# A change to a kernel

A Trainium2 kernel in raw Bass. Each change is traced through the code before it is run; then its result is given, and at the end why.

## The inputs

From the reference program:

~~~python
D_MODEL = 1024
BATCH = 1
SEQ = 512
DEPTH = 2
GRID_W = 64
MIX_WIDTH = 2 * D_MODEL
FOURIER_WIDTH = MIX_WIDTH // 2
N_FOURIER_GROUPS = 4
FOURIER_GROUP = FOURIER_WIDTH // N_FOURIER_GROUPS
ATTN_WIDTH = MIX_WIDTH - FOURIER_WIDTH
HEAD_DIM = 128
N_Q_HEADS = ATTN_WIDTH // HEAD_DIM
N_KV_HEADS = 2
Q_PER_KV = N_Q_HEADS // N_KV_HEADS
KV_WIDTH = N_KV_HEADS * HEAD_DIM
Q_BLOCK = 128
ROPE_THETA = 10000.0
ROPE_AXIS_DIM = HEAD_DIM // 2
RNN_WIDTH = MIX_WIDTH
N_RNN_BLOCKS = 16
RNN_BLOCK = RNN_WIDTH // N_RNN_BLOCKS
CONV_WIDTH = 4
CONV_LEFT = 2
RG_LRU_C = 8.0
NORM_EPS = 1e-6
EVEN_IN_WIDTH = 2 * FOURIER_WIDTH + ATTN_WIDTH + 2 * KV_WIDTH + ATTN_WIDTH
EVEN_SPLITS = (FOURIER_WIDTH,
               2 * FOURIER_WIDTH,
               2 * FOURIER_WIDTH + ATTN_WIDTH,
               2 * FOURIER_WIDTH + ATTN_WIDTH + KV_WIDTH,
               2 * FOURIER_WIDTH + ATTN_WIDTH + 2 * KV_WIDTH)
DEPTH_2 = 1
CHUNK = 64
EPS = 1e-6
GDN_HEADS = 8
GDN_DK = 128
def setup_inputs(seed=0):
    out = dict(first_inputs(seed))
    for name, value in second_inputs(seed + 1).items():
        if name != "x":
            out[name + "_2"] = value
    return out
def setup_inputs(seed=0):
    import zlib
    import numpy as np
    out = dict(_drawn_inputs(seed))
    spreads = {}
    factors = {'q_gain': 8.0,
     'k_gain': 4.675,
     'gate_a_b': 8.0,
     'gate_x_b': 5.785,
     'gdn_out_norm_w_2': 3.96,
     'hgrn_out_norm_w_2': 2.722,
     'norm_xattn_w_2': 5.196,
     'norm_mem_w_2': 5.15,
     'router_group_b_2': 64.0,
     'router_expert_b_2': 30.743,
     'final_norm_w_2': 7.628,
     'norm_ffn_w_2': 8.0}
    for name, (base, spread) in spreads.items():
        noise = np.random.default_rng([zlib.crc32(name.encode()), seed]).standard_normal(out[name].shape)
        drawn = base * np.exp(spread * noise) if base else spread * noise
        out[name] = jnp.asarray(drawn.astype(out[name].dtype))
    for name, factor in factors.items():
        out[name] = (out[name] * factor).astype(out[name].dtype)
    return out
~~~

## The kernel

This version passes the check below. Parts that the changes do not touch are left out, as marked.

~~~python
from contextlib import ExitStack
import numpy as np
import concourse.bass as bass
from concourse import mybir
F32 = mybir.dt.float32
F32R = mybir.dt.float32r
I32 = mybir.dt.int32
U32 = mybir.dt.uint32
ACT = mybir.ActivationFunctionType
ALU = mybir.AluOpType
AX = mybir.AxisListType
P = 128
SEQ = 512
NT = SEQ // P
D = 1024
KD = D // P
# ... lines 17 to 34 left out
NE = NG * EPG
FF = 512
BLK = 64
NRB = SEQ // BLK
OVER = 2 * SEQ // BLK - 1
BLOCKS = NE + OVER
RAW = 4
# ... lines 42 to 87 left out
def build(nc, io):
    ctx = ExitStack()
    sems = {}
    REUSED = {
# ... lines 92 to 148 left out
        "e_in4": ("x_in3", 80),
# ... lines 150 to 156 left out
        "hnT_dve": ("rg_prod", RB),
        "rt_pe": ("ab_done", 2),
        "hnT_pe": ("g_kvT", 2 * HEADS),
        "rt_taken": ("g_ready", 1),
        "rt_exp": ("l2_inv", 2),
        "y_zero": ("par_in", 16 * 11),
        "pair_T": ("y_odd", KD),
        "pair_turned": ("qkT_done", 3 * NT),
        "pair_S": ("qkT_act", 2 * NT),
        "pair_sum": ("rp_hi", RB // 4),
        "pair_added": ("rp_lo", RB // 4),
        "over_in": ("resid_back", 16),
        "over_added": ("g_M32", 2 * HEADS),
        "rt_act": ("ab_act", 2),
        "summed": ("g_kv", 2 * HEADS),
        "g_intra": ("rg_a", 2 * RB),
        "g_decT": ("conv2_base", 3 * HEADS),
        "g_DT": ("conv_base", RB),
        "cum_out": ("rg_sqrt", 2 * RB // BATCH),
        "cum_saved": ("x_in1", 16),
        "cum_back": ("x_in2", 16),
        "l2_saved": ("x_in3", 16),
        "l2_back": ("x_in0", 16),
    }
    def after(name, n):
        return sem(name), (REUSED[name][1] + n if name in REUSED else n)
    def sem(name):
        if name in REUSED:
            name = REUSED[name][0]
        if name not in sems:
            sems[name] = ctx.enter_context(nc.semaphore(name))
        return sems[name]
    BASE = 16512
    cursor = [BASE]
    def place(name, shape, dtype=F32):
        n = int(np.prod(shape[1:])) * 4
        t = nc.alloc_sbuf_tensor_at(name, shape, dtype, offset=cursor[0])
        cursor[0] += (n + 31) // 32 * 32
        return t
    raw = [place(f"raw{s}", [P, 4, 512]) for s in range(RAW)]
    w_hi, w_lo = [], []
    for s in range(SPL):
        w_hi.append(place(f"w_hi{s}", [P, 4, 512], F32R))
        w_lo.append(place(f"w_lo{s}", [P, 4, 512], F32R))
    REG = 16384
    regions = cursor[0]
    cursor[0] += 8 * REG
    def view(name, region, shape, dtype=F32, at=0):
        return nc.alloc_sbuf_tensor_at(name, shape, dtype, offset=regions + region * REG + at)
    masks = place("masks", [P, 11, P])
    ident, m_le, m_gt, m_addT, m_addS = (masks[:, k] for k in range(5))
    m_level = [masks[:, 5, 0:HF], masks[:, 5, HF:], masks[:, 6, 0:HF]]
    ident_half = masks[:, 6, HF:]
    m_hgrn, m_before, ones, iota = (masks[:, k] for k in (7, 8, 9, 10))
    rope_at = cursor[0]
    rope = place("rope", [P, 2, NT, HD])
    par = place("par", [P, 104 + 128 + 96])
    PAR1, PAR2 = 104, 104 + 128
    small = place("small", [P, 784])
    mark_a = place("mark_a", [P, 8])
    mark_d = place("mark_d", [P, 2])
    tokid = place("tokid", [P, NT])
    zeros = place("zeros", [P, D // 4])
    assert cursor[0] <= 229344, cursor[0]
    psum = [ctx.enter_context(nc.psum_tensor(f"bank{b}", [P, 512], F32)) for b in range(8)]
    def dram(name, shape):
        return nc.dram_tensor(name, shape, F32, kind="Internal").ap()
    h_dram = dram("h_dram", [SEQ, D])
    hT_dram = nc.dram_tensor("hT_dram", [P, KD, SEQ], F32R, kind="Internal").ap()
    hn_dram = dram("hn_dram", [2 * SEQ + 1, D])
    r_dram = dram("r_dram", [SEQ, D])
    y_dram = dram("y_dram", [2 * SEQ + 1, D])
    y_over = dram("y_over", [2 * SEQ + 1, D])
    l2_dram = dram("l2_dram", [2, HEADS, SEQ])
    cum_dram = dram("cum_dram", [NT * HEADS, P])
    units, panels = [], []
    split_of = []
    def unit(src):
        u = dict(src=src, split=len(split_of), n=len(units))
        split_of.append(u["n"])
        units.append(u)
# ... lines 238 to 241 left out
    def panel(srcs, evac, nj=4):
# ... lines 243 to 246 left out
        p = dict(units=[u["split"] for u in us], evac=evac, nj=nj, done=done_total[0], at=evac_total[evac],
# ... lines 248 to 255 left out
    def two_panels(firsts, lasts, evac):
# ... lines 257 to 262 left out
        for x, (head, end) in enumerate(zip(us, ends)):
            order = [SIDE_BY_SIDE.index((x, j)) + 1 for j in range(NT)]
            panels.append(dict(units=[u["split"] for u in head + [end]], evac=evac, nj=4,
# ... lines 266 to 272 left out
    def wcol(w, c0, k0=0, rows=D):
        return [w[k:k + 512, c0:c0 + 512].rearrange("(k p) n -> p k n", p=P) for k in range(k0, k0 + rows, 512)]
# ... lines 275 to 284 left out
    pn["even_out"] = [panel(wcol(even_out, c, rows=2 * D), "D") for c in (0, 512)]
# ... lines 286 to 289 left out
    oo = [wcol(odd_out, c, rows=RNN) for c in (0, 512)]
    pn["odd_out"] = two_panels([oo[0][:3], oo[1][:3]], [oo[0][3], oo[1][3]], "D")
    TALL = pn["xr"][0]
    OUT0 = panels[pn["odd_out"][0]]["units"][0]
# ... lines 294 to 335 left out
    probs += [nc.alloc_sbuf_tensor_at(f"probs{2 + b}", [P, SEQ], F32, offset=rope_at + 2048 * b) for b in range(2)]
# ... lines 337 to 357 left out
    gs = [[view(f"gs{e}_{k}", r, [P, 2, P], at=at + 1024 * k) for k in range(8)] for e, (r, at) in enumerate(g_at)]
    nm16 = [view(f"nm16_{e}", r, [P, 2, 2, HF], at=at + 3072) for e, (r, at) in enumerate(g_at)]
    below = [view(f"below_{e}", r, [P, 2, 2, HF], at=at + 4096) for e, (r, at) in enumerate(g_at)]
    nm2 = [view(f"nm2_{e}", r, [P, 2, 2, HF], at=at + 5120) for e, (r, at) in enumerate(g_at)]
    g_R = [view(f"g_R_{e}", r, [P, 2, HF], at=at + 6144) for e, (r, at) in enumerate(g_at)]
    g_kS = [view(f"g_kS_{e}", r, [P, 2, P], at=at + 3072) for e, (r, at) in enumerate(g_at)]
    g_vB = [view(f"g_vB_{e}", r, [P, 2, P], at=at + 1024) for e, (r, at) in enumerate(g_at)]
# ... lines 365 to 386 left out
    xv = view("xv", 4, [P, MEM // P, D], at=8192)
    xpT = [view(f"xpT{b}", 7, [P, MEM // P, SEQ], at=4096 * b) for b in range(2)]
    xprobs = [view(f"xprobs{b}", 7, [P, MEM], at=8192 + 1024 * b) for b in range(4)]
    xo_hi, xo_lo = view("xo_hi", 5, [P, KD, SEQ], F32R), view("xo_lo", 6, [P, KD, SEQ], F32R)
    scan_mask = nc.alloc_sbuf_tensor_at("scan_mask", [P, SEQ], F32, offset=rope_at)
    out_norm = nc.alloc_sbuf_tensor_at("out_norm", [P, 2, HD], F32, offset=rope_at + 2048)
    gdn_par = nc.alloc_sbuf_tensor_at("gdn_par", [P, 2, HEADS], F32, offset=rope_at + 3072)
    hnT = view("hnT", 4, [P, KD, SEQ])
    ffn_gain = view("ffn_gain", 7, [P, D])
    w_router = view("w_router", 7, [P, KD, NG + NE], at=4096)
    b_router = view("b_router", 7, [P, NG + NE], at=8192)
    at6 = [0]
    def scratch(name, shape, dtype=F32):
        t = view(name, 6, shape, dtype, at=8192 + at6[0])
        at6[0] += (int(np.prod(shape[1:])) * 4 + 31) // 32 * 32
        assert at6[0] <= 8192
        return t
    logits = scratch("logits", [P, NT, NG + NE])
    hot_g = scratch("hot_g", [P, NT, NG])
    chosen = scratch("chosen", [P, NT, EPG])
    hot_e = scratch("hot_e", [P, 2, NT, EPG])
    experts = scratch("experts", [P, 2, NT, NE])
    both = scratch("both", [P, NT, NE])
    before = scratch("before", [P, NT + 1, NE])
    steps = scratch("steps", [P, 2, NRB - 1])
    pick = scratch("pick", [P, 2, NT * NE])
    iota_neg = scratch("iota_neg", [P, EPG])
    over_e = scratch("over_e", [P, OVER * NE])
    over_n = scratch("over_n", [P, OVER])
    per_e = [scratch(f"per_e{k}", [P, NE]) for k in range(4)]
    per_t = [scratch(f"per_t{k}", [P, 2 * NT]) for k in range(9)]
    weight = scratch("weight", [P, 2, NT])
    NOBODY = 4 * SEQ
    slot_id = scratch("slot_id", [P, 2 * NT])
    row_end = scratch("row_end", [P, 1])
    tok_of = scratch("tok_of", [BLK, BLOCKS + 1], I32)
    over = scratch("over", [P, OVER + 1], I32)
# ... lines 424 to 429 stand in the diff
            m = (len(split_of) + k) % SPL
            e_hi.append(w_hi[m])
            e_lo.append(w_lo[m])
        else:
            r = (1, 3, 4, 7)[k - 2]
            e_hi.append(view(f"e_hi{k}", r, [P, 4, 512], F32R))
            e_lo.append(view(f"e_lo{k}", r, [P, 4, 512], F32R, at=8192))
    xg = view("xg", 5, [BLK, D])
    bT = view("bT", 5, [P, KD, 2, BLK], F32R, at=4096)
    g_rows, u_rows = (view(n, 5, [P, FF // P, P], at=at) for n, at in (("g_rows", 8192), ("u_rows", 10240)))
    fold = view("fold", 5, [P, BLK], at=12288)
    silu_g, act_h = view("silu_g", 5, [P, FF // P, BLK], at=12544), view("act_h", 5, [P, FF // P, BLK], at=13568)
    aT_hi, aT_lo = view("aT_hi", 6, [P, FF // P, BLK], F32R), view("aT_lo", 6, [P, FF // P, BLK], F32R, at=2048)
    y_rows = view("y_rows", 6, [BLK, D], at=4096)
    PAIR = NE - 2
    y_pair = view("y_pair", 5, [P, D], at=8192)
    pair_of = [scratch(f"pair_of{k}", [P, 2 * NT, 2]) for k in range(2)]
    pair_T, pair_S = (masks[:, k:k + 4].rearrange("p k n -> p (k n)") for k in (1, 5))
    pair_bank = ((0, 1), (2, 4), (5, 6), (3, 7))
    picked = [eraw[t][:].rearrange("p (a b) n -> p a (b n)", a=2) for t in range(NT)]
    last_gain = nc.alloc_sbuf_tensor_at("last_gain", [P, D], F32, offset=rope_at)
    G_EVEN, G_ODD, G_MIX, G_X, G_MEM, CONV_B, LB, LAM = 0, 8, 16, 24, 32, 40, 56, 72
    CONV_W, GATE_AB, GATE_XB, CONV2 = PAR1, PAR1 + 64, PAR1 + 96, PAR2
    SS, RS, DECAY, HALF, LBC, OML, ST, SUMS = 0, 4, 8, 40, 72, 80, 96, 136
    T0, T1, T2, T3 = 200, 232, 264, 296
    ABC, GG, BETA, NBETA, CUM, ECUM, EREST, SB, ELAST, PICK, DEC8 = 328, 392, 424, 456, 488, 520, 552, 584, 616, 648, 712
    qk_gain = small[:, ABC:ABC + 2 * HD].rearrange("p (k d) -> p k d", d=HD)
    def col(c, n=1):
        return small[:, c:c + n]
    def pcol(c, n=1):
        return par[:, c:c + n]
    def f32(ap):
        return ap.bitcast(F32)
    class Chain:
        def __init__(self, eng, name):
            self.eng, self.sem, self.n = eng, sem(name), 0
# ... lines 466 to 481 left out
    for k in range(RAW):
        slot = (len(units) + k) % RAW
        REUSED[f"e_in{k}"] = (f"raw_in{slot}", 16 * len(range(slot, len(units), RAW)))
    unit_free = {u["split"]: u["free"] for u in units}
    apart = {panels[pn["qkv2"][0]]["units"][0]: (view("w_hi_apart", 4, [P, 4, 512], F32R), view("w_lo_apart", 4, [P, 4, 512], F32R, at=8192))}
# ... lines 487 to 493 left out
    r = f = 0
    for name, tiles, features in (("even", NT, KD), ("odd", NT, KD), ("final", NT, 0), ("mix", NT, KD), ("mem", MEM // P, KD),
                                  ("x", NT, KD), ("ffn", NT, 0), ("last", NT, 0)):
        rows_at[name], feat_at[name] = r, f
        r, f = r + tiles, f + features
    def at_row(name, t):
        if name == "final":
            return rows_at["final"] + 2 * t + 1
        if name == "mix":
            return rows_at["final"] + 2 * t + 2
        return rows_at[name] + t + 1
    def norm_bank(name, f):
        base = 4 * (pn[{"even": "f_in", "odd": "xr", "mix": "qkv2", "mem": "xk", "x": "xq"}[name]][0] % 2)
        if name == "mem":
            return psum[base + f // 2][:, (f % 2) * MEM:(f % 2) * MEM + MEM]
        return psum[(base + f) % 8][:]
    def together(eng, k):
        eng.wait_ge(sem("act_stage"), k)
        eng.wait_ge(sem("dve_stage"), k)
    block = ctx.enter_context(nc.Block())
    @block.sync
    def _(sp):
        x_rows = io["x"][0].rearrange("(t p) d -> p t d", p=P)
        def x_tiles(ts):
            for t in ts:
                sp.dma_start(resid[:, t], x_rows[:, t]).then_inc(sem(f"x_in{t}"), 16)
        sp.dma_start(ident, io["c_masks"][0]).then_inc(sem("first_in"), 16)
        sp.dma_start(prow[G_EVEN:G_EVEN + KD, 0], io["even_norm"][0].rearrange("(r p) -> r p", p=P)).then_inc(sem("first_in"), 16)
        x_tiles((0, 1))
        for u in units:
            n, s = u["n"], u["n"] % RAW
            if n == 1:
                x_tiles((2, 3))
            if n >= RAW:
                sp.wait_ge(sem("lo_done"), units[n - RAW]["split"] + 1)
            dst = raw[s][:]
# ... lines 530 to 554 stand in the diff
        fetch(1, 1, DN)
        fetch(2, 2, GU)
        with sp.Fori(2, NE - 1) as e:
            fetch(e + 1, e + 1, GU)
            fetch(e, e, DN)
        fetch(NE - 1, NE - 1, DN)
        together(sp, 23)
        sp.wait_ge(sem("y_saved"), 16 * PAIR)
        sp.wait_ge(sem("gu_lo"), 4 * NE)
        for t in range(NT):
            sp.dma_start(picked[t], y_dram[0:2 * SEQ].rearrange("(a t p) d -> p t a d", p=P, t=NT)[:, t]).then_inc(sem(f"picked{t}"), 16)
        n_over = sp.value_load(over[0:1, OVER:OVER + 1], min_val=0, max_val=OVER)
        with sp.If(n_over > 0):
            sp.wait_ge(*after("pair_added", 2 * NT))
            with sp.Fori(NE, BLOCKS) as b:
                e = sp.value_load(over[0:1, bass.ds(b - NE, 1)], min_val=0, max_val=NE - 1)
                fetch(b, e, GU)
                fetch(b, e, DN, d_done=2)
            sp.wait_ge(sem("y_saved"), 16 * (BLOCKS - 2))
            for t in range(NT):
                sp.dma_start(picked[t], y_over[0:2 * SEQ].rearrange("(a t p) d -> p t a d", p=P, t=NT)[:, t]).then_inc(sem("over_in"), 16)
        out = io["out"][0].rearrange("(t p) d -> p t d", p=P)
        for t in range(NT):
            sp.wait_ge(sem("norm_rows"), at_row("last", t))
            sp.dma_start(out[:, t], resid[:, t]).then_inc(sem("out_saved"), 16)
        sp.wait_ge(*after("out_saved", 16 * NT))
    def raw_arrived(eng, n):
        eng.wait_ge(sem(f"raw_in{n % RAW}"), 16 * (n // RAW + 1))
    @block.gpsimd
    def _(pool):
        def load(dst, src, name):
            pool.dma_start(dst, src).then_inc(sem(name), 16)
        def rows(r, k, src):
            n = src.shape[0]
            load(prow[r:r + n, k], src, "par_in")
        def vec(a):
            return a.rearrange("(r p) -> r p", p=P)
        rows(G_ODD, 0, vec(io["odd_norm"][0]))
        rows(G_MIX, 0, vec(io["norm_mix_w_2"][0]))
        rows(G_X, 0, vec(io["norm_xattn_w_2"][0]))
        rows(G_MEM, 0, vec(io["norm_mem_w_2"][0]))
        rows(CONV_B, 0, vec(io["conv_b"][0]))
        rows(LB, 0, io["hgrn_lb_2"].rearrange("l (r p) -> (l r) p", p=P))
        rows(LAM, 0, io["rglru_lambda"][0].rearrange("l (r p) -> (l r) p", p=P))
        rows(0, 1, io["conv_w"][0].rearrange("l (r p) -> (l r) p", p=P))
        rows(64, 1, io["gate_a_b"][0].rearrange("l r p -> (l r) p"))
        rows(96, 1, io["gate_x_b"][0].rearrange("l r p -> (l r) p"))
        rows(0, 2, io["conv_w_2"][0].rearrange("l (r p) -> (l r) p", p=P))
# ... lines 603 to 626 left out
        def gate_weights(blk):
            for g, w in enumerate(("gate_a_w", "gate_x_w")):
# ... lines 629 to 704 left out
        pool.memset(xg[:], 0.0).then_inc(sem("xg_clear"), 1)
        def gather(b):
            if b:
                pool.wait_ge(sem("x_T"), b)
            pool.indirect_dma_start(out=xg[:], out_offset=None, in_=hn_dram,
                                    in_offset=bass.IndirectOffsetOnAxis(ap=tok_of[:, b:b + 1], axis=0),
                                    bounds_check=2 * SEQ, oob_is_err=False).then_inc(sem("x_rows"), 16)
        def scatter(b):
            pool.wait_ge(sem("y_out"), 2 * b + 2)
            pool.indirect_dma_start(out=y_dram if b < NE else y_over, out_offset=bass.IndirectOffsetOnAxis(ap=tok_of[:, b:b + 1], axis=0),
# ... lines 715 to 732 left out
    def _(pe):
# ... lines 734 to 738 left out
        def gemm_unit(p, ui, act_in, feature, ntok=SEQ, js=None):
            pan = panels[p]
            m = pan["units"][ui]
            last_unit = ui == len(pan["units"]) - 1
            if js is None:
                js = range(pan["nj"])
            if 0 in js:
                pe.wait_ge(sem("lo_done"), m + 1)
            wh, wl = split_to(m)
            for j in js:
                for k in range(4):
# ... lines 750 to 759 left out
                    for x, (st, mv) in enumerate(pairs):
# ... lines 761 to 763 left out
            if not last_unit and pan["nj"] - 1 in js:
# ... lines 765 to 769 left out
        def gemm(ps, act_in, feature, ntok=SEQ):
            for p in ps:
                banks_free(p)
                for ui in range(len(panels[p]["units"])):
                    gemm_unit(p, ui, act_in, feature, ntok)
        def turn(name, t, fs):
            pe.wait_ge(sem("norm_rows"), at_row(name, t))
            for f in fs:
                tr = pe.transpose(norm_bank(name, f)[:, t * P:t * P + P], normed[name][:, t, f * P:f * P + P], ident)
                if t == NT - 1:
                    tr.then_inc(sem("norm_T"), 1)
        def norm(name, after_panels=None):
# ... lines 782 to 785 left out
            for half, p in enumerate(after_panels):
# ... lines 787 to 802 left out
        pe.transpose(psum[0][:, 0:KD], prow[0:KD, 0], ident[0:KD, 0:KD]).then_inc(sem("par_T"), 1)
# ... lines 804 to 809 left out
        def channels(g):
# ... lines 811 to 815 left out
            for x, part in enumerate((RE, RE, IM, IM)):
# ... lines 817 to 830 left out
        for k, n in enumerate((104, 128, 96)):
            pe.transpose(psum[5 + k][:, 0:n], prow[0:n, k], ident[0:n, 0:n]).then_inc(sem("par_T"), 1)
# ... lines 833 to 868 left out
        for t in range(NT):
            pe.wait_ge(sem("rope_done"), t + 1)
            for hg in range(3):
# ... lines 872 to 877 left out
                for h in range(4 * hg, min(4 * hg + 4, NQ + NKV)):
                    src = q_tok[:, t, h * HD:h * HD + HD] if h < NQ else kv_tok[:, t, (h - NQ) * HD:(h - NQ + 1) * HD]
                    tr = pe.transpose(qkT_bank(i)[:, (h % 4) * P:(h % 4) * P + P], src, ident)
# ... lines 881 to 911 left out
        for i in range(n_i):
# ... lines 913 to 919 left out
            for k in range(NT):
                tr = pe.transpose(psum[i % 2][:, k * P:k * P + P], probs[i % 4][:, k * P:k * P + P], ident)
            tr.then_inc(sem("at_tr"), 1)
            for j in {n_i - 3: (0, 1), n_i - 2: (2,), n_i - 1: (3,)}.get(i, ()):
                pe.wait_ge(sem("at_exp"), n_i - 3 + j)
                gemm_unit(pn["even_out"][0], 0, mix, False, js=(j,))
# ... lines 926 to 935 left out
        def tall(p, act_in):
            old = panels[p - 2]
            pe.wait_ge(sem("evac_act" if old["evac"] == "A" else "evac_dve"), old["at"] + old["nj"])
            m = panels[p]["units"][0]
            pe.wait_ge(sem("lo_done"), m + 1)
            wh, wl = split_to(m)
            for j in range(2):
                for k in range(KD):
# ... lines 944 to 946 left out
                    for x, (st, mv) in enumerate(((st_h, ah), (st_l, ah), (st_h, al))):
# ... lines 948 to 966 left out
        def rnn_unit(o, u, js=range(NT)):
# ... lines 968 to 974 left out
            m = pan["units"][u]
            pe.wait_ge(sem("rp_lo"), u + 1)
            pe.wait_ge(sem("lo_done"), m + 1)
            wh, wl = split_to(m)
            for j in js:
                c = slice(j * P, j * P + P)
                for k in range(4):
                    ah, al = rp_hi[:, 4 * u + k, c], rp_lo[:, 4 * u + k, c]
                    for x, (st, mv) in enumerate(((ah, wh[:, k]), (ah, wl[:, k]), (al, wh[:, k]))):
# ... lines 984 to 1005 left out
        def decays():
            pe.wait_ge(sem("ab_lo"), 1)
            for k in range(KD):
                ah, al = hT(k)
                for x, (st, mv) in enumerate(((wab_hi[:, k], ah), (wab_lo[:, k], ah), (wab_hi[:, k], al))):
                    mm = pe.matmul(psum[0][0:2 * HEADS], st, mv, start=k == 0 and x == 0, stop=k == KD - 1 and x == 2)
            mm.then_inc(sem("ab_done"), 1)
        def decays_T():
            pe.wait_ge(sem("ab_act"), 1)
            for t in range(NT):
                tr = pe.transpose(psum[1][:, t * 16:t * 16 + 16], ab_rows[:, t * P:t * P + P], ident[0:16, 0:16])
# ... lines 1017 to 1032 left out
        def two(e, b, at, f, inc=None):
# ... lines 1034 to 1037 left out
        def blocks(e, b, at, f, inc=None):
# ... lines 1039 to 1043 left out
        def two_T(e, b, at, f, inc=None):
            for c in range(2):
                mm = pe.transpose(bank(e, b)[:, at + c * P:at + c * P + P], f(c), ident)
# ... lines 1047 to 1061 left out
        def others(n, es):
            for e in es:
                pe.wait_ge(sem("g_M"), 2 * (n + e) + 2)
                blocks(e, 0, 0, lambda c, r: (gs[e][2][r, c, r], ident[r, r]), "g_NT")
# ... lines 1066 to 1072 left out
        for n, p in enumerate(pn["qkv2"]):
# ... lines 1074 to 1101 left out
        for n in range(0, 2 * HEADS, 4):
# ... lines 1103 to 1127 left out
            for lv in range(2):
                for e in EE:
                    pe.wait_ge(sem(("g_R8", "g_J0")[lv]), n + e + 1)
                    pe.wait_ge(sem(("g_M32", "g_M64")[lv]), n + e + 1)
                    blocks(e, 0, 0, lambda c, r: (g_R[e][r, c], ident[r, r]))
# ... lines 1133 to 1138 left out
            for e in EE:
                pe.wait_ge(sem("g_J1"), n + e + 1)
                for c in range(2):
                    pe.matmul(bank(e, 0)[UP, c * HF:c * HF + HF], g_R[e][UP, c], ident[UP, UP], start=True, stop=True)
# ... lines 1143 to 1188 left out
        def branch(b, w_panels):
# ... lines 1190 to 1192 left out
            for half in range(2):
                last = panels[(pn["og_" + b] + gate)[1 + half]]
                pe.wait_ge(sem("evac_act"), last["at"] + last["nj"])
                for t in range(NT):
                    pe.wait_ge(sem("y_rows"), t + 1 + (NT if b == "b" else 0))
                    for f in range(4):
                        c = (4 * half + f) * P
                        tr = pe.transpose(psum[4 * (gate[1 - half] % 2) + f][:, t * P:t * P + P], o[:, t, c:c + P], ident)
# ... lines 1201 to 1216 left out
        for h in range(HEADS):
            pe.wait_ge(*after("h_kd", h + 1))
            for t in range(NT):
                tr = pe.transpose(psum[h][:, t * P:t * P + P], forget[:, h, t * P:t * P + P], ident)
# ... lines 1221 to 1244 left out
        def from_states(t):
            for h in range(HEADS):
# ... lines 1247 to 1250 left out
                for s, r in enumerate(HALVES):
# ... lines 1252 to 1255 left out
        def from_chunks(t):
            for h in range(HEADS):
                bk, cs = out_bank(t, h)
                for s, r in enumerate(HALVES):
# ... lines 1260 to 1286 left out
        for t in range(MEM // P):
            pe.wait_ge(sem("norm_rows"), at_row("mem", t))
            for f in range(KD):
                tr = pe.transpose(norm_bank("mem", f)[:, t * P:t * P + P], mem_xs[:, t, f * P:f * P + P], ident)
# ... lines 1291 to 1337 left out
        for i in range(n_x):
# ... lines 1339 to 1346 left out
            for m in range(MEM // P):
                tr = pe.transpose(psum[i % 2][:, m * P:m * P + P], xprobs[i % 4][:, m * P:m * P + P], ident)
            tr.then_inc(sem("xa_tr"), 1)
            if i % NT == 1 and i >= NT:
                xattend(i // NT - 1)
            for j in {n_x - 3: (0, 1), n_x - 2: (2,), n_x - 1: (3,)}.get(i, ()):
                pe.wait_ge(*after("xa_exp", n_x - 3 + j))
                gemm_unit(pn["xo"][0], 0, attended, False, js=(j,))
        xattend(XH - 1)
        stage(wait=False)
        gemm_unit(pn["xo"][0], 1, attended, False)
        gemm(pn["xo"][1:2], attended, False)
        stage(wait=False)
        first = 4 * (pn["xo"][0] % 2)
        def turn_ffn(t, fs):
            pe.wait_ge(sem("norm_rows"), at_row("ffn", t))
            for f in fs:
                tr = pe.transpose(psum[(first + f) % 8][:, t * P:t * P + P], xs[:, t, f * P:f * P + P], ident)
                if t == NT - 1:
                    tr.then_inc(sem("hnT_pe"), 1)
        for half, p in enumerate(pn["xo"]):
            pe.wait_ge(sem("evac_dve"), panels[p]["at"] + panels[p]["nj"])
            for t in range(NT - 1):
                turn_ffn(t, range(4 * half, 4 * half + 4))
        turn_ffn(NT - 1, range(KD))
        pe.wait_ge(*after("router_in", 16 * 5))
        R = NG + NE
        for k in range(KD):
            pe.wait_ge(*after(("hnT_act", "hnT_dve")[k % 2], k // 2 + 1))
            for t in range(NT):
                mm = pe.matmul(psum[first][:, t * R:t * R + R], hnT[:, k, t * P:t * P + P], w_router[:, k], start=k + t == 0, stop=k + t == KD + NT - 2)
        mm.then_inc(sem("rt_pe"), 1)
        pe.wait_ge(*after("rt_taken", 1))
        pe.matmul(psum[1][:, 0:(NT + 1) * NE], ones, before[:].rearrange("p t e -> p (t e)"), start=True, stop=False)
        pe.matmul(psum[1][:, 0:NT * NE], m_before, both[:].rearrange("p t e -> p (t e)"), start=False, stop=True).then_inc(sem("rt_pe"), 1)
        pe.wait_ge(*after("rt_taken", 2))
        for n in range(2 * NT):
            mm = pe.matmul(psum[3][0:BLK, 0:BLOCKS + 1], hot_r[:, n], hot_b[:, n], start=n == 0, stop=n == 2 * NT - 1)
        mm.then_inc(sem("rt_pe"), 1)
# ... lines 1386 to 1392 stand in the diff
            pe.wait_ge(sem("x_rows"), 16 * b + 16)
        def gate_up(b, first=False, rows_next=True):
            if not first:
                pe.wait_ge(sem("gu_out"), 2 * b)
            for u in range(4):
                if u == 0:
                    pe.wait_ge(sem("x_lo"), b + 1)
                pe.wait_ge(sem("gu_lo"), 4 * b + u + 1)
                for k in range(4):
                    if rows_next and u == 3 and k == 2:
                        rows_there(b + 1)
                    f = 4 * (u % 2) + k
                    rows = bT[:, f].rearrange("p s r -> p (s r)")
                    pe.matmul(psum[u // 2][:], rows, e_hi[u][:, k], start=f == 0, stop=False)
                    mm = pe.matmul(psum[u // 2][:], rows, e_lo[u][:, k], start=False, stop=f == KD - 1)
                mm.then_inc(sem("gu_used"), 1)
        def acts_T(b, first=False):
            pe.wait_ge(sem("gu_out"), 2 * b + 2)
            if not first:
                pe.wait_ge(sem("e_prod"), b)
            for g, rows in enumerate((g_rows, u_rows)):
                for k in range(FF // P):
                    c = (g * (FF // P) + k) * BLK
                    tr = pe.matmul(psum[4][:, c:c + BLK], rows[:, k], fold[:], start=True, stop=True)
            tr.then_inc(sem("h_T"), 1)
        def down_unit(b, u, done=0):
            hi, lo = e_hi[4 + u], e_lo[4 + u]
            pe.wait_ge(sem("d_lo"), 2 * b + (u + 1 - 2 * done))
            for k in (2 * u, 2 * u + 1):
                for half in range(2):
                    out, w = psum[5 + half][0:BLK], 2 * (k % 2) + half
                    pe.matmul(out, aT_hi[:, k], hi[:, w], start=k == 0, stop=False)
                    pe.matmul(out, aT_hi[:, k], lo[:, w], start=False, stop=False)
                    mm = pe.matmul(out, aT_lo[:, k], hi[:, w], start=False, stop=k == 3)
            mm.then_inc(sem("d_used"), 1)
        def down(b, us=range(2), first=False, done=0):
            if 0 in us:
                pe.wait_ge(sem("h_lo"), b + (1 - done))
                if not first:
                    pe.wait_ge(sem("y_out"), 2 * b)
            for u in us:
                down_unit(b, u, done)
        def last_down():
# ... lines 1436 to 1442 stand in the diff
                    if u == 1:
                        mm.then_inc(sem("d_used"), 1)
        def pair_sums():
            pe.wait_ge(sem("gu_out"), 2 * NE)
            for t in range(NT):
                for half in range(2):
                    pe.wait_ge(sem("y_out"), 2 * NE - 1 + (half if t < NT - 1 else 1))
                    pe.matmul(psum[pair_bank[t][half]][:], pair_S[:, t * P:t * P + P], y_pair[:, 512 * half:512 * half + 512],
                              start=True, stop=True).then_inc(sem("pair_sum"), 1)
        rows_there(0)
        rows_T(0)
        gate_up(0, True)
        rows_T(1)
        pe.wait_ge(*after("pair_T", 1))
        for t in range(NT):
            tr = pe.transpose(psum[7][:, t * P:t * P + P], pair_T[:, t * P:t * P + P], ident)
        tr.then_inc(sem("pair_turned"), 1)
        acts_T(0, True)
        gate_up(1)
        rows_T(2)
        down(0, first=True)
        acts_T(1)
        with pe.Fori(2, NE - 1) as e:
            gate_up(e)
            rows_T(e + 1)
            down(e - 1)
            acts_T(e)
        gate_up(NE - 1, rows_next=False)
        down(NE - 2, (0,))
        acts_T(NE - 1)
        down(NE - 2, (1,))
        last_down()
        pair_sums()
        n_over = pe.value_load(over[0:1, OVER:OVER + 1], min_val=0, max_val=OVER)
        with pe.If(n_over > 0):
            pe.wait_ge(*after("pair_added", 2 * NT))
# ... lines 1479 to 1485 stand in the diff
                down(b, done=1)
    @block.scalar
    def _(act):
        stage_n = [0]
        next_hi = [0]
        def stage(wait=True):
            stage_n[0] += 1
            act.activation(mark_a[0:1, 0:1], mark_a[0:1, 1:2], ACT.Copy).then_inc(sem("act_stage"), 1)
            if wait:
                together(act, stage_n[0])
        def hi_to(m_end):
            while next_hi[0] < min(m_end, len(split_of)):
                m = next_hi[0]
                n = split_of[m]
                raw_arrived(act, n)
                if m >= SPL and m not in apart:
                    act.wait_ge(sem(unit_free[m - SPL][0]), unit_free[m - SPL][1])
                act.activation(split_to(m)[0][:], raw[n % RAW][:], ACT.Copy).then_inc(sem("hi_done"), 1)
                next_hi[0] += 1
        def gemm(ps, evac, ahead=SPL):
            for x, p in enumerate(ps):
                m0 = panels[p]["units"][0]
                hi_to(m0 + 2)
                if x and evac:
                    read(ps[x - 1], x - 1, evac)
                hi_to(m0 + len(panels[p]["units"]))
            if ahead:
                hi_to(next_hi[0] + 1)
            if evac:
                read(ps[-1], len(ps) - 1, evac)
            hi_to(panels[ps[-1]]["units"][-1] + 1 + ahead)
        def read(p, x, evac):
            for j in range(panels[p]["nj"]):
                act.wait_ge(sem("panel_done"), panels[p]["done_at"][j])
                ins = evac(x, j, psum[4 * (p % 2) + j])
                if panels[p]["evac"] == "A":
                    ins.then_inc(sem("evac_act"), 1)
        def to(dst, func=ACT.Copy, **kw):
# ... lines 1524 to 1553 left out
        for k, (r, n, c) in enumerate(((KD, 104 - KD, KD), (0, 128, PAR1), (0, 96, PAR2))):
# ... lines 1555 to 1636 left out
        def sigmoids(blk):
            if blk >= BATCH:
                act.wait_ge(sem("rg_prod"), blk - BATCH + 1)
            for d in range(2):
                it = 2 * blk + d
                for g, dst in enumerate((rr, ri)):
# ... lines 1643 to 1665 left out
        first = panels[TALL]["units"][0]
# ... lines 1667 to 1748 left out
        def gbank(e, b, at=0, n=256):
            return psum[2 * e + b][:, at:at + n].rearrange("p (c j) -> p c j", j=P)
        def halves(e, b, at=0, n=P, r=slice(0, P)):
# ... lines 1752 to 1766 left out
        m = panels[pn["qkv2"][0]]["units"][0]
# ... lines 1768 to 1928 left out
        gemm(pn["xk"], lambda x, j, bank: act.activation(xkT[:, 4 * x + j], bank[:, 0:MEM], ACT.Copy))
        gemm(pn["xv"], to(lambda x, j: xv[:, j, x * 512:x * 512 + 512]))
        norm_T("x", G_X, hT_hi)
        gemm(pn["xq"][0:1], to(lambda x, j: xqT[:, j]))
        act.activation(mark_a[0:1, 3:4], mark_a[0:1, 1:2], ACT.Exp)
        n_x = XH * NT
        def xevac(i):
            h, t = i // NT, i % NT
            act.wait_ge(*after("xa_tr", i + 1))
            if h >= 2:
                act.wait_ge(*after("xa_av", 2 * (h - 2) + 2))
            act.activation(xpT[h % 2][:, :, t * P:t * P + P], psum[i % 2][:, 0:MEM].rearrange("p (k s) -> p k s", s=P),
                           ACT.Copy).then_inc(sem("xa_pT"), 1)
        def xhead_hi(h):
            for c in range(2):
                act.wait_ge(*after("xa_av", 2 * h + c + 1))
                act.activation(xo_hi[:, 2 * h + c], psum[2 + c][:], ACT.Copy).then_inc(sem("xa_hi"), 1)
        for i in range(n_x):
            act.wait_ge(*after("xa_max", i + 1))
            if i >= 4:
                act.wait_ge(*after("xa_tr", i - 3))
            act.activation(xprobs[i % 4][:], psum[4 + i % 4][:, 0:MEM], ACT.Exp, bias=col(T0 + i), scale=XD ** -0.5,
                           accum_out=col(SUMS + i)).then_inc(sem("xa_exp"), 1)
            if i == 2:
                read(pn["xq"][1], 1, to(lambda x, j: xqT[:, 4 + j]))
                stage(wait=False)
            if i >= 2:
                xevac(i - 2)
            if i % NT == 3 and i >= NT:
                xhead_hi(i // NT - 1)
            if i in (4, 8):
                hi_to(next_hi[0] + 1)
        xevac(n_x - 2)
        xevac(n_x - 1)
        xhead_hi(XH - 1)
        stage()
# ... lines 1965 to 1971 stand in the diff
        stage(wait=False)
        norm_rows("ffn", resid, added=pn["xo"][-1])
        for f in range(0, KD, 2):
            act.wait_ge(*after("hnT_pe", f + 1))
            act.activation(hnT[:, f], psum[(4 * (pn["xo"][0] % 2) + f) % 8][:], ACT.Copy).then_inc(sem("hnT_act"), 1)
        gu_hi(0, range(3), True)
        act.wait_ge(*after("rt_exp", 1))
        act.activation(logits[:, :, 0:NG], logits[:, :, 0:NG], ACT.Exp).then_inc(sem("rt_act"), 1)
# ... lines 1980 to 1986 stand in the diff
        act.wait_ge(*after("rt_pe", 1))
        d_hi(0, 0, True)
        d_hi(0, 1, True)
        act.wait_ge(sem("hn_saved"), 16 * 3)
        gu_hi(0, (3,), True)
        stage()
        def gu_out(b, g, first=False):
            act.wait_ge(sem("gu_used"), 4 * b + 2 * g + 2)
            if not first:
                act.wait_ge(sem("h_T"), b)
            act.activation((g_rows, u_rows)[g][:], psum[g][:].rearrange("r (p k) -> r k p", k=FF // P),
                           ACT.Copy).then_inc(sem("gu_out"), 1)
        def silu_of_gate(b, first=False):
            act.wait_ge(sem("h_T"), b + 1)
            if not first:
                act.wait_ge(sem("e_prod"), b)
            act.activation(silu_g[:], psum[4][:, 0:256].rearrange("p (k r) -> p k r", r=BLK), ACT.Silu).then_inc(sem("e_silu"), 1)
        def x_hi(b, first=False):
            act.wait_ge(sem("x_T"), b + 1)
            if not first:
                act.wait_ge(sem("gu_used"), 4 * b)
            act.activation(bT[:, :, 0], psum[2][:].rearrange("p (k r) -> p k r", r=BLK), ACT.Copy).then_inc(sem("x_hi"), 1)
        def h_hi(b, first=False):
            act.wait_ge(sem("e_prod"), b + 1)
            if not first:
                act.wait_ge(sem("d_used"), 2 * b)
            act.activation(aT_hi[:], act_h[:], ACT.Copy).then_inc(sem("h_hi"), 1)
        def y_half(b, u, first=False, done=0):
            act.wait_ge(sem("d_used"), 2 * b + 2)
            if not first:
                act.wait_ge(sem("y_saved"), 16 * (b - done))
            act.activation(y_rows[:, 512 * u:512 * u + 512], psum[5 + u][0:BLK], ACT.Copy).then_inc(sem("y_out"), 1)
        def step(e, y=True, first=False, ahead=True, last_first=False):
            if ahead:
                gu_hi(e + 1, (0,))
            gu_out(e, 0, first)
# ... lines 2023 to 2074 left out
    def _(dve):
# ... lines 2076 to 2083 left out
        def lo_to(m_end):
            while next_lo[0] < min(m_end, len(split_of)):
                m = next_lo[0]
                dve.wait_ge(sem("hi_done"), m + 1)
                dve.tensor_tensor(split_to(m)[1][:], raw[split_of[m] % RAW][:], f32(split_to(m)[0][:]),
                                  ALU.subtract).then_inc(sem("lo_done"), 1)
                next_lo[0] += 1
        def gemm(ps, evac, ahead=SPL, before_last=None, read_last=True):
            for x, p in enumerate(ps):
                m0 = panels[p]["units"][0]
# ... lines 2094 to 2096 left out
                lo_to(m0 + len(panels[p]["units"]))
# ... lines 2098 to 2103 left out
            lo_to(panels[ps[-1]]["units"][-1] + 1 + ahead)
# ... lines 2105 to 2118 left out
        def scale(name, src, t, rows=None, gain=None):
            out = rows if rows is not None else (mem_xs if name == "mem" else normed[name])
# ... lines 2121 to 2127 left out
        def norm_rows(name, src, tiles=range(NT), add=None, **kw):
            for x, t in enumerate(tiles):
# ... lines 2130 to 2323 left out
        first = panels[TALL]["units"][0]
# ... lines 2325 to 2456 left out
        def gbank(e, b, at=0):
# ... lines 2458 to 2460 left out
        def halves(e, b, at=0, r=slice(0, P)):
# ... lines 2462 to 2492 left out
        m = panels[pn["qkv2"][0]]["units"][0]
# ... lines 2494 to 2565 left out
        for t in range(NT):
# ... lines 2567 to 2576 left out
            if t < NT - 1:
# ... lines 2578 to 2581 left out
                for hg in range(2):
                    hs = slice(4 * hg, 4 * hg + 4)
                    dve.wait_ge(*after("s_ds", 2 * t + hg + 1))
                    ds = psum[4 + hg][:].rearrange("p (h d) -> p h d", d=P)
                    if t:
                        dve.tensor_tensor(s_out[:, hs], ds, s_out[:, hs], ALU.add).then_inc(sem("s_new"), 1)
                    else:
                        dve.tensor_copy(s_out[:, hs], ds).then_inc(sem("s_new"), 1)
# ... lines 2590 to 2735 left out
        def gu_lo(b, us):
            for u in us:
                dve.wait_ge(sem("gu_hi"), 4 * b + u + 1)
                dve.tensor_tensor(e_lo[u][:], eraw[u][:], f32(e_hi[u][:]), ALU.subtract).then_inc(sem("gu_lo"), 1)
# ... lines 2740 to 2746 left out
        for a in range(2):
            own(dve.tensor_scalar(slot_id[:, a * NT:a * NT + NT], tokid[:], float(a * SEQ - NOBODY), None, ALU.add))
            own(dve.tensor_scalar(steps[:, a], iota[:, 1:NRB], float(BLK), 0.5 - a, ALU.mult, ALU.add))
        own(dve.tensor_scalar(row_end[:], ident[:, BLK - 1:BLK], float(2 * SEQ - NOBODY), float(NOBODY), ALU.mult, ALU.add))
        own(dve.memset(before[:, 0], 0.0))
        own(dve.tensor_tensor(fold[:], ident[:, 0:BLK], ident[:, BLK:P], ALU.add))
        own.wait()
        gu_lo(0, range(3))
# ... lines 2755 to 2789 left out
        pos, _, first, further, r = per_t[0:5]
# ... lines 2791 to 2819 left out
        own(dve.scalar_tensor_tensor(r[:], further[:], float(-BLK), pos[:], ALU.mult, ALU.add))
# ... lines 2821 to 2824 left out
        for hot, ids, n in ((hot_r, r, BLK), (hot_b, first, BLOCKS + 1)):
# ... lines 2826 to 2836 left out
        own.link(dve.tensor_scalar(tok_of[:], psum[3][0:BLK, 0:BLOCKS + 1], float(NOBODY), row_end[0:BLK], ALU.add, ALU.min))
        stage()
        def d_lo(b, us, done=0):
            for u in us:
                dve.wait_ge(sem("d_hi"), 2 * b + (u + 1 - done))
                dve.tensor_tensor(e_lo[4 + u][:], eraw[4 + u][:], f32(e_hi[4 + u][:]), ALU.subtract).then_inc(sem("d_lo"), 1)
        def product(b, first=False, done=0):
# ... lines 2844 to 2846 left out
            dve.tensor_tensor(act_h[:], psum[4][:, 256:512].rearrange("p (k r) -> p k r", r=BLK), silu_g[:],
                              ALU.mult).then_inc(sem("e_prod"), 1)
        def x_lo(b):
            dve.wait_ge(sem("x_hi"), b + 1)
            dve.tensor_tensor(bT[:, :, 1], psum[2][:].rearrange("p (k r) -> p k r", r=BLK), f32(bT[:, :, 0]),
# ... lines 2852 to 2855 left out
        gu_lo(0, (3,))
        d_lo(0, range(2))
# ... lines 2858 to 2861 left out
        wide = [P, NT, 2, BLK]
        for a, half in enumerate((pair_T, pair_S)):
# ... lines 2864 to 2868 left out
        gu_lo(1, (0, 1, 2))
        x_lo(1)
        gu_lo(1, (3,))
# ... lines 2872 to 2876 left out
        with dve.Fori(1, NE - 1) as e:
            gu_lo(e + 1, (0, 1, 2))
            x_lo(e + 1)
            gu_lo(e + 1, (3,))
            d_lo(e, (0,))
            product(e)
            d_lo(e, (1,))
# ... lines 2884 to 2898 left out
        with dve.If(n_over > 0):
            with dve.Fori(NE, BLOCKS) as b:
                gu_lo(b, range(4))
                x_lo(b)
                product(b, done=1)
                d_lo(b, range(2), done=2)
# ... lines 2905 to 2914 left out
        for t in range(NT):
            scale("last", resid, t, rows=resid, gain=last_gain)
    ctx.close()
INPUTS = ["x", "even_norm", "even_w_in", "fourier_w", "q_gain", "k_gain", "even_w_out", "odd_norm", "odd_w_in",
# ... lines 2919 to 2922 left out
          "router_group_b_2", "router_expert_w_2", "router_expert_b_2", "expert_w_gate_2", "expert_w_up_2",
          "expert_w_down_2", "final_norm_w_2"]
# ... lines 2925 to 2930 left out
    io = {name: nc.dram_tensor(name, a.shape, mybir.dt.from_np(a.dtype), kind="ExternalInput").ap()
          for name, a in arrays.items()}
# ... lines 2933 to 2936 left out
~~~

## The check

Each version is built for the chip and then run in the instruction-level simulator with its race detector on. The run must end, and the outputs must be finite and agree with the reference within bounds. A version can fail by a data race, a semaphore race, a deadlock, NaN or inf, wrong values, a read of memory that it has not written, or a refusal by the build. The simulator fills memory that was never written with NaN and refuses most reads of bytes that still belong to an earlier tile.

## Change 1, to the kernel above

~~~diff
--- before.py
+++ after.py
@@ -424,6 +424,9 @@
     hot_r = view("hot_r", 5, [P, 2 * NT, BLK], at=8192)
     hot_b = view("hot_b", 5, [P, 2 * NT, BLOCKS + 1], at=4096)
     eraw = [raw[(len(units) + k) % RAW] for k in range(4)] + [view(f"eraw{k}", 2, [P, 4, 512], at=8192 * k) for k in range(2)]
+    assert len(units) % RAW in (0, 2)
+    whole_at = [BASE + 8192 * ((len(units) + k) % RAW) for k in (0, 2)] + [regions + 2 * REG]
+    whole = [nc.alloc_sbuf_tensor_at(f"whole{j}", [P, KD, 512], F32, offset=at) for j, at in enumerate(whole_at)]
     e_hi, e_lo = [], []
     for k in range(6):
         if k < 2:
@@ -530,25 +533,24 @@
             if u["src"].shape[1] == KD:
                 dst = dst.rearrange("p k (h n) -> p (k h) n", h=2)
             sp.dma_start(dst, u["src"]).then_inc(sem(f"raw_in{s}"), 16)
-        def expert(e, k):
-            if k < 4:
-                w = io["expert_w_gate_2" if k < 2 else "expert_w_up_2"][0]
-                return w[bass.ds(e, 1)].rearrange("a (h p k) n -> p (a h) k n", p=P, k=4)[:, k % 2]
-            w = io["expert_w_down_2"][0]
-            return w[bass.ds(e, 1)].rearrange("a (p k) (h n) -> p (a k h) n", p=P, h=2)[:, 4 * (k - 4):4 * (k - 4) + 4]
-        def fetch(b, e, ks, first=False, d_done=0):
-            for k in ks:
+        def expert(e, j):
+            w = io[("expert_w_gate_2", "expert_w_up_2", "expert_w_down_2")[j]][0][bass.ds(e, 1)]
+            if j < 2:
+                return w.rearrange("a (p k) n -> p (a k) n", p=P)
+            return w.rearrange("a (p k) (h n) -> p (a k h) n", p=P, h=2)
+        def fetch(b, e, js, first=False, d_done=0):
+            for j in js:
                 if not first:
-                    if k < 4:
-                        sp.wait_ge(sem("gu_lo"), 4 * b + (k - 3))
+                    if j < 2:
+                        sp.wait_ge(sem("gu_lo"), 4 * b + (2 * j - 2))
                     else:
-                        sp.wait_ge(sem("d_lo"), 2 * b + (k - 5 - d_done))
-                sp.dma_start(eraw[k][:], expert(e, k)).then_inc(sem(f"e_in{k}"), 16)
-        GU, DN = range(4), (4, 5)
-        for k in GU:
-            u = units[len(units) - RAW + k]
-            sp.wait_ge(sem("lo_done"), u["split"] + 1)
-            fetch(0, 0, [k], True)
+                        sp.wait_ge(sem("d_lo"), 2 * b - d_done if d_done else 2 * b)
+                sp.dma_start(whole[j][:], expert(e, j)).then_inc(sem(f"e_in{2 * j}"), 16)
+        GU, DN = (0, 1), (2,)
+        for j in GU:
+            for u in units[len(units) - RAW + 2 * j:len(units) - RAW + 2 * j + 2]:
+                sp.wait_ge(sem("lo_done"), u["split"] + 1)
+            fetch(0, 0, [j], True)
         together(sp, 20)
         fetch(0, 0, DN, True)
         fetch(1, 1, GU)
@@ -1386,7 +1388,7 @@
         stage()
         def rows_T(b):
             for f in range(KD):
-                rows = xg[:, 512 * (f // 4) + f % 4:512 * (f // 4) + 512:4]
+                rows = xg[:, f:D:KD]
                 tr = pe.transpose(psum[2][:, f * BLK:f * BLK + BLK], rows, ident[0:BLK, 0:BLK])
             tr.then_inc(sem("x_T"), 1)
         def rows_there(b):
@@ -1436,7 +1438,7 @@
             pe.wait_ge(*after("pair_S", 1))
             pe.wait_ge(sem("e_prod"), NE)
             for u in range(2):
-                pe.wait_ge(*after(f"e_in{4 + u}", 16 * NE))
+                pe.wait_ge(*after("e_in4", 16 * NE))
                 for half in range(2):
                     for k in (2 * u, 2 * u + 1):
                         mm = pe.matmul(psum[(3, 7)[half]][LOW], act_h[:, k], eraw[4 + u][:, 2 * (k % 2) + half], start=k == 0, stop=k == 3)
@@ -1479,7 +1481,7 @@
             with pe.Fori(NE, BLOCKS) as b:
                 pe.wait_ge(sem("x_lo"), b)
                 rows_there(b)
-                pe.matmul(psum[2][:, 0:BLK], xg[:, 0:512:4], ident[0:BLK, 0:BLK], start=True, stop=True)
+                pe.matmul(psum[2][:, 0:BLK], xg[:, 0:D:KD], ident[0:BLK, 0:BLK], start=True, stop=True)
                 rows_T(b)
                 gate_up(b, rows_next=False)
                 acts_T(b)
@@ -1965,7 +1967,7 @@
         gemm(pn["xo"], None)
         def gu_hi(b, us, first=False):
             for u in us:
-                act.wait_ge(*after(f"e_in{u}", 16 * b + 16))
+                act.wait_ge(*after(f"e_in{2 * (u // 2)}", 16 * b + 16))
                 if not first:
                     act.wait_ge(sem("gu_used"), 4 * b + (u - 3))
                 act.activation(e_hi[u][:], eraw[u][:], ACT.Copy).then_inc(sem("gu_hi"), 1)
@@ -1980,7 +1982,7 @@
         act.wait_ge(*after("rt_exp", 2))
         act.activation(weight[:, 1], weight[:, 1], ACT.Exp).then_inc(sem("rt_act"), 1)
         def d_hi(b, u, first=False):
-            act.wait_ge(*after(f"e_in{4 + u}", 16 * b + 16))
+            act.wait_ge(*after("e_in4", 16 * b + 16))
             if not first:
                 act.wait_ge(sem("d_used"), 2 * b + (u - 1))
             act.activation(e_hi[4 + u][:], eraw[4 + u][:], ACT.Copy).then_inc(sem("d_hi"), 1)
~~~

### Trace

**1. The diff, hunk by hunk.**
- H1: adds an assert on `len(units) % RAW` and three SBUF tensors `whole0..2`, [128, 8, 512] fp32, laid over pairs of `raw` slots and over region 2.
- H2: `expert` and `fetch` move a whole matrix per DMA into `whole[j]`. They increment `e_in0`, `e_in2`, `e_in4`, with new waits on `gu_lo`, `d_lo`, `lo_done`. The gate/up row mapping changes.
- H3: `rows_T` reads `xg[:, f:D:KD]`, output psum[2].
- H4: `last_down` waits on `e_in4` for both u.
- H5: the overflow loop's leading matmul reads `xg[:, 0:D:KD]`.
- H6: `gu_hi` waits on `e_in{2*(u//2)}`.
- H7: `d_hi` waits on `e_in4`.

**2. Geometry (H1).** Each `raw` is 4·512·4 = 8192 bytes, placed first from `BASE` = 16512, so slot s starts at 16512 + 8192·s. `whole` is 8·512·4 = 16384 bytes, two slots.
- Remainder 0: whole0 covers slots 0,1 (eraw0, eraw1) and whole1 slots 2,3.
- Remainder 2: whole0 covers slots 2,3 (eraw0, eraw1) and whole1 slots 0,1.
- whole2 starts at `regions + 2 * REG`, where eraw4 (at 0) and eraw5 (at 8192) lie, and fills the region's 16384 bytes exactly.

No new space is taken. Does the assert hold? The unit list is partly left out, so the remainder cannot be formed. An odd count would stop the build.

**3. Names.** The DMA now writes under `whole{j}`. `gu_hi`, `gu_lo`, `d_hi`, `d_lo` and `last_down` still read under `eraw[u]`, that is `raw{s}` and `eraw0/1`. For the `raw` names the unit loop wrote earlier under the same name. The two region-2 views `f"eraw{k}"` lose their only printed writer, `sp.dma_start(eraw[k][:], ...)`, so their bytes now arrive only under `whole2`. Does the check count that as another tile's bytes? These are fixed-address tensors, not pool tiles, and step 2 shows every byte read was written by the DMA waited on. How the simulator treats ownership between fixed-address aliases, the Trainium skill does not say. The point stays a risk that no printed line decides.

**4. Gate/up mapping (H2, H3).** `"a (p k) n -> p (a k) n"` on 1024 rows gives k = 8: `whole[j][p, k]` is row 8p + k, shape [128, 8, 512], equal to the destination. So `eraw[u][:, k]` holds rows 8p + 4(u%2) + k. In `gate_up`, `f = 4 * (u % 2) + k` pairs it with `bT[:, f]`. `xg[:, f:D:KD]` takes columns f, f+8, …: f=0 ends at 1016 and f=7 at 1023, 128 each, so partition p of the transpose is feature 8p + f. Weight row and feature agree for every f. The operand is [64, 128] fp32 in SBUF with step 8 along the partition, where step 4 stood before. H5 keeps the same shape and matches f=0.

**5. Down mapping.** The old code sliced `[:, 4*(k-4):4*(k-4)+4]` of the same rearranged [128, 8, 512] view into eraw4 and eraw5. The unsliced view lands index 0..3 in eraw4 and 4..7 in eraw5, byte for byte as before. Each partition reads 16 KiB of contiguous DRAM, far from any descriptor limit.

**6. Semaphore bases.** `REUSED[f"e_in{k}"]` for k = 0..3 maps to `raw_in{slot}` with base 16 × that slot's units, and `e_in4` maps to `x_in3` with base 80. `e_in0`, `e_in2` and `e_in4` still get one increment of 16 per block, so `16 * b + 16` above the base means block b. `e_in1`, `e_in3` and `e_in5` lose their increments. The printed waits on them (H4, H6, H7) are all moved. ScalarE lines 2023 to 2074 and VectorE lines 2884 to 2898 are left out.

**7. First fetch.** `units[len-4+2j : len-4+2j+2]` for j=0 are units len−4 and len−3, with slots (len)%4 and (len+1)%4, those of whole0. For j=1 they are the slots of whole1. `lo_done` follows `hi_done` in `lo_to`, so both readers of each slot are finished. The last increment of the reused `raw_in{slot}` precedes that `lo_done` too, through `raw_arrived`. The down fetch stays behind `together(sp, 20)`.

**8. Gate/up reuse.** `gu_lo` counts 4 per block, and unit u of block b−1 brings it to 4(b−1) + u + 1. The new wait is 4b + 2j − 2.
- b=1: j=0 waits 2 (units 0,1 of block 0), j=1 waits 4.
- b=10: 38 and 40.
- b=NE−1: 4NE−6 and 4NE−4.

Each equals the old wait for k=1 and k=3, the later unit of the pair. `gu_lo` waits on `gu_hi`, so ScalarE's reads of both halves are covered. Can two DMAs be in flight on `e_in0`? The Trainium skill's page "DMA: Bandwidth & Descriptors" warns that a shared semaphore can then be met early. Block b's fetch waits on `gu_lo` of block b−1, which came after ScalarE's wait for block b−1's full 16, so one is in flight at a time.

**9. Down reuse.** The wait is 2b for `d_done` = 0, the old k=5 value: b=1 waits 2, b=NE−1 waits 2NE−2. With `d_done=2` it is 2b − 2, and the old k=5 value was 2b + (5−5−2), the same.
- b=NE waits 2NE−2, the total after blocks 0..NE−2; block NE−1 goes through `last_down`, which reads eraw directly. Those reads precede `pair_sums`, and SP waits `pair_added` first.
- b=NE+1 waits 2NE, reached by `d_lo(NE, range(2), done=2)`.

`last_down` waits `16 * NE` on `e_in4`, block NE−1's DMA, which carries both halves.

**10. Deadlock.** SP's sequence of waits is now a subsequence of the old one, so SP reaches the pair's DMA wherever it reached the old second DMA. What changes is that unit 0 (or 2, or d-half 0) of block b needs the later `lo` of block b−1.
- `fetch(1,1,GU)` j=0 needs `gu_lo` 2, from `gu_lo(0, range(3))`. That needs `gu_hi(0, range(3), True)`, whose u=2 waits on `e_in2`, issued once the last `lo_done` is in; ScalarE reaches it after `gemm(pn["xo"], None)`.
- j=1 needs `gu_lo(0, (3,))`, which precedes `gu_lo(1, (0, 1, 2))` on VectorE.
- In the loop, `gu_lo(e+1, (3,))` precedes the next trip's `gu_lo(e+2, …)`, and `d_lo(e, (1,))` precedes `d_lo(e+1, (0,))`.
- SP's `fetch(e, e, DN)` follows `fetch(e+1, e+1, GU)`, which needs `gu_lo` 4e+4, block e complete, given in VectorE's trip e−1.

A cycle would arise if ScalarE issued a block-b copy ahead of a block b−1 copy of the same pair. The printed `gu_hi(e + 1, (0,))` opens `step(e)`, and VectorE's order puts unit 1 of block e a trip earlier. The rest of `step` is left out.

**11. `picked`.** These DMAs write eraw0..3 after `gu_lo` reaches 4·NE, by which point every gate/up DMA has landed and been read. In the overflow branch the fetches follow `pair_added`, and the second `picked` load follows `y_saved`.

**12. Weighing.** Addresses, row mappings, counts and waits all agree, and no printed line gives a fault. Two risks remain open: the alias names of step 3 and the assert of step 2. The riskiest new access is the 16 KiB write into `whole[j]` over two units still being read, closed by `sp.wait_ge(sem("gu_lo"), 4 * b + (2 * j - 2))` and the `d_lo` wait at 2b. The forecast is a pass.

Verdict before the run: it passes the check (chance of passing: 80 in 100).

### Result

The version read memory that it had not written, or went out of bounds.

~~~text
RuntimeError: Attempt to read data for sbuf tensor raw2_51 (id: 8) accessed memory that's potentially conflicting with
  - whole0_264 (line 429, 
~~~

## Trying a fix

Step 3 of the trace left this fault as its open risk. The message names a read of `raw2_51` whose bytes conflict with `whole0_264`; the text is cut after `(line 429, `. `eraw[0]` is `raw[2]` at remainder 2, while `fetch` writes `whole[0]`. A repair must make all six `eraw` readers, and `picked`, name the tensor that the DMA wrote.

~~~diff
--- before.py
+++ after.py
@@ -424,8 +424,8 @@
     hot_r = view("hot_r", 5, [P, 2 * NT, BLK], at=8192)
     hot_b = view("hot_b", 5, [P, 2 * NT, BLOCKS + 1], at=4096)
-    eraw = [raw[(len(units) + k) % RAW] for k in range(4)] + [view(f"eraw{k}", 2, [P, 4, 512], at=8192 * k) for k in range(2)]
     assert len(units) % RAW in (0, 2)
     whole_at = [BASE + 8192 * ((len(units) + k) % RAW) for k in (0, 2)] + [regions + 2 * REG]
     whole = [nc.alloc_sbuf_tensor_at(f"whole{j}", [P, KD, 512], F32, offset=at) for j, at in enumerate(whole_at)]
+    eraw = [whole[k // 2][:, 4 * (k % 2):4 * (k % 2) + 4] for k in range(6)]
     e_hi, e_lo = [], []
     for k in range(6):
~~~

Each `eraw[k]` becomes a [128, 4, 512] slice of `whole[k // 2]` at the same bytes as before, so `gu_hi`, `gu_lo`, `d_hi`, `d_lo`, `last_down` and `picked` all use the names that the DMAs write. Addresses, counts and space stay the same. Two risks remain: a left-out line may still wait on `e_in1`, `e_in3` or `e_in5`, or may use `eraw` in a way that a slice does not allow. A pass is likely. Chance of passing: 84 in 100.

The patched version passed the check.

The run confirms that naming the reads by the fetched tensor clears the refusal. Addresses, DMAs and waits are as in change 1, so the program does the same and only the check is quieted (not run on a chip); nothing of the change is given up. The cause says a repair "must make" `picked` follow too. That is false: `picked[t]` is filled by its own DMA, under its own tensor's name, and would have kept writer and reader together.

## Why change 1 failed

The rule comes from the check's description and the message: for most reads, bytes last written under one tensor may not be read under another laid over them. The earlier passing kernel was protected because each fetch wrote `eraw[k][:]`, the tensor that was read. By the code only the checker objects: the addresses coincide, and each read waits for its DMA's full 16 (not run on a chip).

The trace in hindsight. Step 3 saw the mismatch and then let it go. It cleared the very tensors that failed with "For the `raw` names the unit loop wrote earlier under the same name". That assumed an earlier write keeps ownership, but the latest writer of those bytes is the fetch into `whole[j]`.

It also said "These are fixed-address tensors, not pool tiles" and called the point "a risk that no printed line decides". This kernel is raw Bass with no pools, so the check's sentence about bytes of another tile had only such tensors to apply to here. H1's separate tensors, H2's write and the unchanged reads of `eraw[u]` decide it. Step 12 then said "no printed line gives a fault", which is false, and ranked a fault present on every schedule as an open risk.

The assert doubted in step 2 held. The wait counts of steps 8 and 9 recount correctly, and the patched version keeps those waits.

To carry over. When a change writes SBUF through a new fixed-address tensor laid over existing ones, find the most recent writer's tensor for each read. If it differs from the tensor being read, the simulator refuses most such reads, as it did this one, even though addresses and waits are right.
